# A change to a kernel

A Trainium2 kernel in Tile. Each change is traced through the code before it is run; then its result is given, and at the end why.

## The inputs

From the reference program:

~~~python
D_MODEL = 2048
BATCH = 1
SEQ = 256
DEPTH = 2
HEAD_DIM = 128
MIX_WIDTH = D_MODEL
GDN_HEADS = MIX_WIDTH // (2 * HEAD_DIM)
GDN_WIDTH = GDN_HEADS * HEAD_DIM
LRU_WIDTH = MIX_WIDTH - GDN_WIDTH
LRU_BLOCK = HEAD_DIM
LRU_BLOCKS = LRU_WIDTH // LRU_BLOCK
FOX_HEADS = MIX_WIDTH // (2 * HEAD_DIM)
FOX_WIDTH = FOX_HEADS * HEAD_DIM
MOBA_HEADS = (MIX_WIDTH - FOX_WIDTH) // HEAD_DIM
MOBA_WIDTH = MOBA_HEADS * HEAD_DIM
CONV_WIDTH = 4
GDN_CHUNK = 64
LRU_C = 8.0
FOX_Q_BLOCK = 128
MOBA_BLOCK = 256
MOBA_TOPK = 3
MOBA_Q_CHUNK = 16
ROPE_THETA = 500000.0
ROPE_DIM = HEAD_DIM // 4
D_FF = ((8 * D_MODEL + 3 * 256 - 1) // (3 * 256)) * 256
NORM_EPS = 1e-6
N_EVEN = (DEPTH + 1) // 2
N_ODD = DEPTH // 2
AB_SIZES = (GDN_WIDTH, GDN_WIDTH, GDN_WIDTH, GDN_WIDTH, GDN_HEADS, GDN_HEADS, LRU_WIDTH, LRU_WIDTH)
AB_IN = 4 * GDN_WIDTH + 2 * GDN_HEADS + 2 * LRU_WIDTH
CD_SIZES = (FOX_WIDTH, FOX_WIDTH, FOX_WIDTH, FOX_HEADS, MOBA_WIDTH, MOBA_WIDTH, MOBA_WIDTH)
~~~

The reference program's inputs, by name, type and shape:

~~~text
x: float32 [1, 256, 2048]
ab_norm: float32 [1, 2048]
ab_w_in: float32 [1, 2048, 6160]
ab_conv_qkv: float32 [1, 4, 3072]
ab_a_log: float32 [1, 8]
ab_dt_bias: float32 [1, 8]
ab_out_norm: float32 [1, 128]
ab_lru_conv_w: float32 [1, 4, 1024]
ab_lru_conv_b: float32 [1, 1024]
ab_lru_wa: float32 [1, 8, 128, 128]
ab_lru_ba: float32 [1, 1024]
ab_lru_wx: float32 [1, 8, 128, 128]
ab_lru_bx: float32 [1, 1024]
ab_lru_lambda: float32 [1, 1024]
ab_w_out: float32 [1, 2048, 2048]
cd_norm: float32 [1, 2048]
cd_w_in: float32 [1, 2048, 6152]
cd_f_bias: float32 [1, 8]
cd_w_out: float32 [1, 2048, 2048]
ffn_norm: float32 [2, 2048]
ffn_w_gate: float32 [2, 2048, 5632]
ffn_w_up: float32 [2, 2048, 5632]
ffn_w_down: float32 [2, 5632, 2048]
final_norm: float32 [2048]
~~~

## The kernel

This version passes the check below. Parts that the changes do not touch are left out, as marked.

~~~python
import concourse.bass as bass
from concourse import mybir
from concourse.mybir import dt
F32, F32R, I32 = dt.float32, dt.float32r, dt.int32
AF = mybir.ActivationFunctionType
ALU = mybir.AluOpType
AX = mybir.AxisListType
PSUM = bass.MemoryType.PSUM
D = 2048
T = 256
NK = D // 128
NH = 8
FF = 5632
NJ = FF // 128
NB = FF // 512
EPS = 1e-6
SCALE = 128 ** -0.5
_COLS = [("n0", 16), ("n1", 16), ("n2", 16), ("n3", 16), ("cq", 96), ("cl", 32), ("clb", 8),
         ("lba", 8), ("lbx", 8), ("lam", 8), ("on", 1), ("alog", 8), ("dtb", 8), ("fb", 8)]
COL, _o = {}, 0
for _n, _w in _COLS:
    COL[_n] = (_o, _o + _w)
    _o += _w
NCOL = _o
_TABS = [("ident", 128), ("e16", 16), ("e8", 8), ("ones", 128), ("vm", 128), ("u", 128), ("mz", 128), ("mneg", 128), ("mb", 128),
         ("ml", 32), ("i16", 16), ("half", 2)]
TAB, _o = {}, 0
for _n, _w in _TABS:
    TAB[_n] = (_o, _o + _w)
    _o += _w
NTAB = _o
NTAB0 = 280
HB = 8
class Phase:
    def tile(self, *a, **k):
        return self.pool.tile(*a, **k)
def body(tc, A, out):
    nc = tc.nc
    PE, S, V, G = nc.tensor, nc.scalar, nc.vector, nc.gpsimd
    from contextlib import ExitStack
    es = ExitStack()
    pool = lambda name, bufs, **kw: es.enter_context(tc.tile_pool(name=name, bufs=bufs, **kw))
    cst = pool("cst", 1)
    res = pool("res", 1)
    wr = pool("wr", 3)
    wh = pool("wh", 4)
    wl = pool("wl", 3)
    acc = pool("acc", 4, space=PSUM)
    msp = pool("msp", 4, space=PSUM)
    mx, ogp, fp = Phase(), Phase(), Phase()
    loads, more = [0], []
    def phase(mixer):
        st = ExitStack()
        sub = lambda name, bufs: st.enter_context(tc.tile_pool(name=name, bufs=bufs))
        ogp.pool = sub("og" if mixer else "hid", 3 if mixer else 1)
        if not mixer:
            fp.pool = sub("fp", 1)
        mx.pool = sub("mx" if mixer else "fx", 1)
        more[:] = [] if mixer else [1]
        loads[0] = -12
        return st
    def ms(shape, name):
        return msp.tile(shape, F32, tag="ms", name=name)
    h = res.tile([128, 2, D], F32, name="h")
    X = res.tile([128, NK, 2, T], F32R, name="X", tag="X")
    tab = cst.tile([128, NTAB], F32, name="tab")
    col = cst.tile([128, NCOL], F32, name="col")
    nc.scalar.dma_start(col[:, 0:16], A["col"][:, 0:16])
    wz = tab[:, 0:256]
    V.memset(wz, 0.0)
    S.activation(wz[:, 0:1], wz[:, 1:2], AF.Copy)
    Pz = ms([128, 256], "Pz")
    for _ in range(3):
        PE.matmul(Pz, wz[:, 128:256], wz[:, 0:256], start=True, stop=True)
    tb = {n: tab[:, a:b] for n, (a, b) in TAB.items()}
    cl = {n: col[:, a:b] for n, (a, b) in COL.items()}
    def rsqrt(y, x, tmp):
        V.tensor_scalar(out=tmp.bitcast(I32), in0=x.bitcast(I32), scalar1=1, scalar2=None, op0=ALU.logical_shift_right)
        V.tensor_scalar(out=y.bitcast(I32), in0=tmp.bitcast(I32), scalar1=-1, scalar2=0x5F3759DF,
                        op0=ALU.mult, op1=ALU.add)
        for _ in range(3):
            V.tensor_tensor(out=tmp, in0=y, in1=y, op=ALU.mult)
            V.scalar_tensor_tensor(out=tmp, in0=tmp, scalar=-0.5, in1=x, op0=ALU.mult, op1=ALU.mult)
            V.scalar_tensor_tensor(out=y, in0=tmp, scalar=1.5, in1=y, op0=ALU.add, op1=ALU.mult)
    def log1p_exp_negabs(y, x, n, name):
        u = mx.tile([128, n], F32, name=name + "_u", tag="sm", bufs=12)
        z = mx.tile([128, n], F32, name=name + "_z", tag="sm", bufs=12)
        z2 = mx.tile([128, n], F32, name=name + "_z2", tag="sm", bufs=12)
        V.scalar_tensor_tensor(out=u, in0=x, scalar=-1.0, in1=x, op0=ALU.mult, op1=ALU.min)
        S.activation(u, u, AF.Exp)
        yield
        V.tensor_scalar_add(z, u, 2.0)
        V.reciprocal(z, z)
        V.tensor_tensor(out=z, in0=z, in1=u, op=ALU.mult)
        V.tensor_tensor(out=z2, in0=z, in1=z, op=ALU.mult)
        V.tensor_scalar(out=y, in0=z2, scalar1=2.0 / 19, scalar2=2.0 / 17, op0=ALU.mult, op1=ALU.add)
        for c in (15, 13, 11, 9, 7, 5, 3, 1):
            V.tensor_tensor(out=y, in0=y, in1=z2, op=ALU.mult)
            V.tensor_scalar_add(y, y, 2.0 / c)
        V.tensor_tensor(out=y, in0=y, in1=z, op=ALU.mult)
    tasks, done, turns = [], set(), [1]
    count = [0]
    def start(gen, pace=2):
        if next(gen, tasks) is not tasks:
            tasks.append([count[0], gen, pace])
    def step(t):
        tasks.remove(t)
        if next(t[1], tasks) is not tasks:
            tasks.append([count[0], *t[1:]])
    def run(gen):
        while True:
            try:
                next(gen)
            except StopIteration as e:
                return e.value
    def need(what):
        while what not in done:
            step(tasks[0])
    def finish():
        while tasks:
            step(tasks[0])
    def tick():
        count[0] += 1
        n = 0
        odd = not more and count[0] % 2
        for t in list(tasks)[::turns[0]]:
            if count[0] - t[0] >= t[2] and n < (2 if more else 4) and not (odd and t[2] > 1):
                step(t)
                n += 1
    def load(src):
        loads[0] += 1
        if more and loads[0] > 0 and loads[0] % 7 in (1, 3, 5, 6):
            raw = mx.tile([128, 1024], F32, name="raw4", tag="raw4", bufs=4)
        else:
            raw = wr.tile([128, 1024], F32, name="raw")
        nc.sync.dma_start(raw, src)
        return raw
    def split(raw):
        hi = wh.tile([128, 1024], F32R, name="whi")
        lo = wl.tile([128, 1024], F32R, name="wlo")
        S.copy(hi, raw)
        V.tensor_sub(lo, raw, hi.bitcast(F32))
        return hi, lo
    def unit(src):
        return split(load(src))
    def wstat(src, wide=False, mid=None, spare=False):
        n = 2 if wide else 1
        P = ms([128, n, T], "Pw") if spare else acc.tile([128, n, T], F32, name="Pw", tag="acc")
        for u in range(2):
            hi, lo = (t.rearrange("p (k n) -> p k n", n=128) for t in unit(src[u]))
            for kk in range(8):
                k = 8 * u + kk
                if wide:
                    PE.matmul(P.rearrange("p a b -> p (a b)"), hi[:, kk], X[:, k].rearrange("p a b -> p (a b)"),
                              start=k == 0, stop=False)
                else:
                    PE.matmul(P[:, 0], hi[:, kk], X[:, k, 0], start=k == 0, stop=False)
                    PE.matmul(P[:, 0], hi[:, kk], X[:, k, 1], start=False, stop=False)
                PE.matmul(P[:, 0], lo[:, kk], X[:, k, 0], start=False, stop=k == NK - 1)
            if u == 1 and mid:
                mid()
            tick()
        return P if wide else P[:, 0]
    def first(src, n, w):
        xt = ogp.tile([128, NK, T], F32, name="xt", tag="og")
        rawb = ogp.tile([128, 4, 1024], F32, name="rawb", tag="og")
        raws = [h[:, u // 2, u % 2 * 1024:u % 2 * 1024 + 1024] for u in range(4)] + [rawb[:, u] for u in range(4)]
        Ps = [acc.tile([128, T], F32, name="Pw", tag="acc") for _ in range(n)]
        xload = lambda a, b: nc.sync.dma_start(xt[:, a:b], A["xt"][:, a:b])
        for u, raw in enumerate(raws):
            sv = src[:, 2 * u:2 * u + 2].rearrange("p k n -> p (k n)")
            if u == 0:
                for k in range(2):
                    xload(k, k + 1)
                    nc.sync.dma_start(raw[:, k * 512:k * 512 + 512], sv[:, k * 512:k * 512 + 512])
                continue
            xload(2 * u, 2 * u + 2)
            nc.sync.dma_start(raw, sv)
            if u == 5:
                nc.sync.dma_start(tab[:, 0:NTAB0], A["tab"][:, 0:NTAB0])
                nc.sync.dma_start(col[:, 16:], A["col"][:, 16:])
        for u, raw in enumerate(raws):
            hi = wh.tile([128, 1024], F32R, name="whi")
            lo = wl.tile([128, 1024], F32R, name="wlo")
            parts = [(0, 1), (1, 2)] if u == 0 else [(0, 2)]
            for a, b in parts:
                for k in range(2 * u + a, 2 * u + b):
                    S.activation(X[:, k, 0], xt[:, k], AF.Copy, scale=w[:, k:k + 1])
                    V.scalar_tensor_tensor(out=X[:, k, 1], in0=xt[:, k], scalar=w[:, k:k + 1], in1=X[:, k, 0].bitcast(F32),
                                           op0=ALU.mult, op1=ALU.subtract)
                c = slice(512 * a, 512 * b)
                S.copy(hi[:, c], raw[:, c])
                V.tensor_sub(lo[:, c], raw[:, c], hi[:, c].bitcast(F32))
                for k in range(2 * u + a, 2 * u + b):
                    for i, P in enumerate(Ps):
                        ws = slice((k % 2 * n + i) * 128, (k % 2 * n + i + 1) * 128)
                        PE.matmul(P, hi[:, ws], X[:, k, 0], start=k == 0, stop=False)
                        PE.matmul(P, hi[:, ws], X[:, k, 1], start=False, stop=False)
                        PE.matmul(P, lo[:, ws], X[:, k, 0], start=False, stop=k == NK - 1)
            if u % 2:
                tc.keep_in_program_order(S.activation(xt[:, 2 * u - 2:2 * u + 2], xt[:, 2 * u - 2:2 * u + 2], AF.Square))
        return Ps, xt
    def squares(sq):
        add = lambda a, b: V.tensor_tensor(out=sq[:, a], in0=sq[:, a], in1=sq[:, b], op=ALU.add)
        add(slice(0, 4), slice(4, 8))
        add(slice(8, 12), slice(12, 16))
        yield
        for a, n in ((8, 4), (2, 2), (1, 1)):
            add(slice(0, n), slice(a, a + n))
        yield
        P = ms([128, 2], "Prs")
        for t in range(2):
            PE.matmul(P[:, t:t + 1], sq[:, 0, t * 128:(t + 1) * 128], tb["ones"][:, 0:1], start=True, stop=True)
        rstd(P)
    def scaled(P, name, scale=1.0, tag="t1", bufs=5):
        a = mx.tile([128, T], F32, name=name, tag=tag, bufs=bufs)
        S.copy(a, P[:, 1])
        V.tensor_tensor(out=a, in0=P[:, 0], in1=a, op=ALU.add)
        if scale == 1.0:
            V.tensor_tensor(out=a, in0=a, in1=nrm["rb"], op=ALU.mult)
        else:
            V.scalar_tensor_tensor(out=a, in0=a, scalar=scale, in1=nrm["rb"], op0=ALU.mult, op1=ALU.mult)
        return a
    def xstat(xk, srcs, tail=0):
        Ps = [acc.tile([128, 512], F32, name=f"Px{t}", tag="acc") for t in range(2)]
        n = len(srcs) * 2
        held = []
        for u, src in enumerate(srcs):
            w = [t.rearrange("p (k n) -> p k n", n=512) for t in unit(src)]
            held.append((u, w))
            if u < len(srcs) - tail:
                todo, held = [(u, w, (0, 1))], []
            elif u < len(srcs) - 1:
                continue
            else:
                todo = [(*x, (t,)) for t in range(2) for x in held]
            for u1, (hi, lo), tt in todo:
                for kk in range(2):
                    k = 2 * u1 + kk
                    x = xk(k)
                    for t in tt:
                        ts = slice(t * 128, (t + 1) * 128)
                        PE.matmul(Ps[t], x[:, 0, ts], hi[:, kk], start=k == 0, stop=False)
                        PE.matmul(Ps[t], x[:, 0, ts], lo[:, kk], start=False, stop=False)
                        PE.matmul(Ps[t], x[:, 1, ts], hi[:, kk], start=False, stop=k == n - 1)
            tick()
        return Ps
    ssp = res.tile([128, 2, 4], F32, name="ssp")
    nrm = {}
    def sumsq(g, *ts):
        for t in ts or range(2):
            j = (mx.tile([128, 1024], F32, name="junk", tag="T", bufs=3)[:, 0:512] if more else
                 mx.tile([128, 512], F32, name="junk", tag="t2", bufs=4))
            S.activation(j, h[:, t, g * 512:(g + 1) * 512], AF.Square, accum_out=ssp[:, t, g:g + 1])
    def to_x(g, w, late=False):
        if late:
            yield
        for kt in range(4 * g, 4 * g + 4):
            P = ms([128, T], "Pt")
            for t in range(2):
                PE.transpose(P[:, t * 128:(t + 1) * 128], h[:, t, kt * 128:(kt + 1) * 128], tb["ident"])
            S.activation(X[:, kt, 0], P, AF.Copy, scale=w[:, kt:kt + 1])
            V.scalar_tensor_tensor(out=X[:, kt, 1], in0=P, scalar=w[:, kt:kt + 1], in1=X[:, kt, 0].bitcast(F32),
                                   op0=ALU.mult, op1=ALU.subtract)
    def rstd(P=None):
        x = mx.tile([128, 2], F32, name="rx", tag="sm", bufs=12)
        tmp = mx.tile([128, 2], F32, name="rt", tag="sm", bufs=12)
        rs = res.tile([128, 2], F32, name="rs", tag="rs", bufs=2)
        if P is None:
            V.tensor_reduce(out=x, in_=ssp, axis=AX.X, op=ALU.add)
            P = x
        V.tensor_scalar(out=x, in0=P, scalar1=1.0 / D, scalar2=EPS, op0=ALU.mult, op1=ALU.add)
        rsqrt(rs, x, tmp)
        nrm["rs"] = rs
    def rstd_rows():
        rs = nrm["rs"]
        dg = mx.tile([128, 2, 128], F32, name="dg", tag="t1", bufs=5)
        P = ms([128, 2, 128], "Prb")
        for t in range(2):
            V.tensor_scalar_mul(dg[:, t], tb["ident"], rs[:, t:t + 1])
            PE.matmul(P[:, t], tb["ones"], dg[:, t], start=True, stop=True)
        rb = res.tile([128, T], F32, name="rb", tag="rb", bufs=1)
        S.copy(rb, P.rearrange("p a b -> p (a b)"))
        nrm["rb"] = rb
    def out_proj(xk, srcs4, then=None, tail=0):
        for g in range(4):
            Ps = xstat(xk, srcs4(g), tail if g == 3 else 0)
            for t in range(2):
                hs = h[:, t, g * 512:(g + 1) * 512]
                V.tensor_tensor(out=hs, in0=Ps[t], in1=hs, op=ALU.add)
            if then:
                then(g)
    def norm_then(w):
        def f(g):
            sumsq(g)
            start(to_x(g, w, late=True))
            if g == 3:
                finish()
        return f
    def total(a, b, name):
        t = mx.tile([128, 1024], F32, name=name, tag="T", bufs=3)
        V.tensor_tensor(out=t, in0=a, in1=b, op=ALU.add)
        hi = fp.tile([128, 1024], F32R, name="thi", tag="thi", bufs=2)
        lo = fp.tile([128, 1024], F32R, name="tlo", tag="tlo", bufs=2)
        S.copy(hi, t)
        V.tensor_sub(lo, t, hi.bitcast(F32))
        return t, (hi, lo)
    def combine(x4):
        f = mx.tile([128, 4, T], F32, name="cf", tag="T", bufs=3)
        c = mx.tile([128, 4, 2, 128], F32, name="cc4", tag="T", bufs=3)
        r = fp.tile([128, 2, 4, 2, 128], F32R, name="comb", tag="comb", bufs=3)
        V.tensor_tensor(out=f, in0=x4[:, :, 0].bitcast(F32), in1=x4[:, :, 1].bitcast(F32), op=ALU.add)
        a11, a21, a12, a22 = (f[:, 2 * j:2 * j + 2, t * 128:(t + 1) * 128] for j in range(2) for t in range(2))
        for i, (x, y) in enumerate(((a21, a22), (a21, a11), (a22, c[:, 1]), (a12, c[:, 2]))):
            V.tensor_tensor(out=c[:, i], in0=x, in1=y, op=ALU.subtract)
        S.copy(r[:, 0], c)
        V.tensor_tensor(out=r[:, 1], in0=c, in1=r[:, 0].bitcast(F32), op=ALU.subtract)
        return r
    class Bank:
        def __init__(self, t, n):
            self.t, self.n, self.i = t, n, 0
        def add(self, A, B):
            hi, lo = (t.rearrange("p (k n) -> p k n", n=512) for t in B)
            for kk in range(2):
                xh, xl = A(kk)
                PE.matmul(self.t, xh, hi[:, kk], start=self.i == kk == 0, stop=False)
                PE.matmul(self.t, xh, lo[:, kk], start=False, stop=False)
                PE.matmul(self.t, xl, hi[:, kk], start=False, stop=kk == 1 and self.i == self.n - 1)
            self.i += 1
    def block(src, x, comb, nd, hooks, tail=0, lead=2):
        plain = [(i, u) for m in range(nd) if m not in comb for u in (2 * m, 2 * m + 1) for i in range(2)]
        n, ns = len(plain) // 2, len(comb)
        F = [[Bank(acc.tile([128, 512], F32, name=f"F{t}{i}", tag="acc"), n + (ns if t * i == 0 else 0)) for i in range(2)]
             for t in range(2)]
        M = [Bank(ms([128, 512], f"M{j}"), ns) for j in range(4)] if ns else []
        def xs(k, t):
            return [x(k)[:, j, t * 128:(t + 1) * 128] for j in range(2)]
        def seven(m):
            c = comb[m]()
            cx = lambda i: lambda kk: [c[:, j, i, kk] for j in range(2)]
            q = lambda j, t: lambda kk: xs(4 * m + 2 * j + kk, t)
            b11 = load(src(0, 2 * m))
            M[0].add(q(0, 0), split(b11))
            yield
            b12 = load(src(1, 2 * m))
            t, w = total(b11, b12, "T1")
            M[1].add(cx(0), w)
            yield
            b22 = load(src(1, 2 * m + 1))
            F[0][1].add(cx(3), split(b22))
            yield
            M[3].add(cx(1), total(b12, b22, "T3")[1])
            yield
            t, w = total(t, b22, "T2")
            M[2].add(cx(2), w)
            yield
            b21 = load(src(0, 2 * m + 1))
            F[0][0].add(q(1, 0), split(b21))
            yield
            F[1][0].add(q(1, 1), total(t, b21, "T4")[1])
            yield
        def ends():
            c1, v, w5, w7 = (mx.tile([128, 512], F32, name=f"e{i}", tag=f"e{i}", bufs=1) for i in range(4))
            S.copy(c1, M[0].t)
            for o, a, b, op in ((v, M[2], c1, ALU.subtract), (w5, M[1], v, ALU.add), (v, M[3], v, ALU.add), (w7, M[3], w5, ALU.add)):
                V.tensor_tensor(out=o, in0=a.t, in1=b, op=op)
            return [[c1, w5], [v, w7]]
        sevens = [s for m in comb for s in [seven(m)] for _ in range(7)]
        trail = 3 if ns == 1 and nd > 3 else 2
        gaps = max(len(plain) - lead - trail, 1)
        held, e, k = [], None, 0
        for j, (i, u) in enumerate(plain):
            if j in hooks:
                hooks[j]()
            w = unit(src(i, u))
            held.append((i, u, w))
            if j < len(plain) - tail:
                todo, held = [(*held[0], (0, 1))], []
            elif j < len(plain) - 1:
                continue
            else:
                todo = [(*y, (t,)) for t in range(2) for y in held]
            for i1, u1, w1, tt in todo:
                for t in tt:
                    F[t][i1].add(lambda kk: xs(2 * u1 + kk, t), w1)
            tick()
            while k < len(sevens) and k < (j - lead + 2) * len(sevens) // gaps:
                next(sevens[k])
                k += 1
                if k == len(sevens):
                    e = ends()
        return [[y.t for y in f] for f in F], e
    def ffn(L, then, fin=None):
        gu, dn = A[f"gu{L}"], A[f"dn{L}"]
        todo, cx, ch = [], {}, {}
        def turn():
            Ps = []
            for hid, j, t, a in todo:
                P = ms([128, 4, 128], "Ph")
                for i in range(4):
                    PE.transpose(P[:, i], a[:, i * 128:(i + 1) * 128], tb["ident"])
                Ps.append((P, hid[:, 4 * j:4 * j + 4, :, t * 128:(t + 1) * 128]))
            todo.clear()
            for P, d in Ps:
                S.copy(d[:, :, 0], P)
                V.tensor_tensor(out=d[:, :, 1], in0=P, in1=d[:, :, 0].bitcast(F32), op=ALU.subtract)
        b = 0
        for groups in ((0, 2, 2, 2), (2, 2, 2, 2), (2, 2, 2)):
            piece = len(groups)
            hid = ogp.tile([128, 16, 2, T], F32R, name="hid", tag="hid")
            late = {4: lambda hid=hid: ch.update({0: combine(hid[:, 0:4])})}
            for j in range(piece):
                hooks = {2: turn} if todo else {}
                if b == 0:
                    hooks[5] = lambda: cx.update({0: combine(X[:, 0:4])})
                    hooks[8] = rstd
                    hooks[10] = lambda: cx.update({1: combine(X[:, 4:8])})
                if j == 1 and piece == 3:
                    hooks.update(late)
                F, e = block(lambda i, u: gu[b, u, i], lambda k: X[:, k], {m: lambda m=m: cx[m] for m in range(groups[j])}, 4, hooks)
                a = [fp.tile([128, 512], F32, name=f"fa{t}", tag="fa", bufs=2) for t in range(2)]
                for t in range(2):
                    if e:
                        V.tensor_tensor(out=a[t], in0=F[t][0], in1=e[t][0], op=(ALU.add, ALU.subtract)[t])
                    S.activation(a[t], a[t] if e else F[t][0], AF.Silu, scale=nrm["rs"][:, t:t + 1])
                for t in range(2):
                    if e:
                        V.tensor_tensor(out=e[t][1], in0=F[t][1], in1=e[t][1], op=ALU.add)
                    V.scalar_tensor_tensor(out=a[t], in0=e[t][1] if e else F[t][1], scalar=nrm["rs"][:, t:t + 1], in1=a[t],
                                           op0=ALU.mult, op1=ALU.mult)
                    todo.append((hid, j, t, a[t]))
                b += 1
            u0 = 2 * (b - piece)
            for p in range(2):
                end = b == NB and p == 1
                hooks = {2: turn} if todo else {}
                if p == 0 and piece == 4:
                    hooks.update(late)
                F, e = block(lambda i, u: dn[2 * p + i, u0 + u], lambda k: hid[:, k], {0: lambda: ch[0]}, piece, hooks,
                             3 if end and fin else 0, 5 if 4 in hooks else 2)
                hs = [[h[:, t, (2 * p + i) * 512:(2 * p + i + 1) * 512] for i in range(2)] for t in range(2)]
                for t in range(2):
                    for i in range(2):
                        V.tensor_tensor(out=e[t][i], in0=hs[t][i], in1=e[t][i], op=ALU.subtract if t > i else ALU.add)
                for t in range(2):
                    for i in range(2):
                        V.tensor_tensor(out=hs[t][i], in0=F[t][i], in1=e[t][i], op=ALU.add)
                    if end and fin:
                        fin(t)
                if b == NB and not (end and fin):
                    then(2 * p)
                    then(2 * p + 1)
    def small_proj(src, n):
        raw = mx.tile([128, NK, n], F32, name="sraw", tag="t1", bufs=5)
        nc.sync.dma_start(raw, src)
        yield
        w = mx.tile([128, NK, 2, n], F32R, name="sw2", tag="t2", bufs=4)
        S.copy(w[:, :, 0], raw)
        V.tensor_sub(w[:, :, 1], raw, w[:, :, 0].bitcast(F32))
        yield
        P = ms([2 * n, 2 * T], "Ps")
        for k in range(NK):
            PE.matmul(P, w[:, k].rearrange("p a b -> p (a b)"), X[:, k].rearrange("p a b -> p (a b)"),
                      start=k == 0, stop=k == NK - 1)
        sp = mx.tile([2 * n, 2, T], F32, name="sp", tag="t2", bufs=4)
        S.copy(sp.rearrange("p a b -> p (a b)"), P)
        yield
        Q = ms([128, 2, n], "Psq")
        e = tb[f"e{n}"][0:2 * n]
        for t in range(2):
            for i in range(2):
                PE.matmul(Q[:, t], sp[:, i, t * 128:(t + 1) * 128], e, start=i == 0, stop=i == 1)
        o = mx.tile([128, 2, n], F32, name="so", tag="so", bufs=1)
        for t in range(2):
            V.tensor_scalar_mul(o[:, t], Q[:, t], nrm["rs"][:, t:t + 1])
        return o
    def conv(P, w, bias=None):
        x = mx.tile([128, T], F32, name="cx", tag="cx", bufs=2)
        if len(P.shape) == 3:
            S.copy(x, P[:, 1])
            V.tensor_tensor(out=x, in0=P[:, 0], in1=x, op=ALU.add)
            P = x
        V.tensor_tensor(out=x, in0=P, in1=nrm["rb"], op=ALU.mult)
        c = mx.tile([128, T], F32, name="cv", tag="cv", bufs=4)
        if bias is None:
            S.activation(c, x, AF.Copy, scale=w[:, 3:4])
        else:
            S.activation(c, x, AF.Identity, scale=w[:, 3:4], bias=bias)
        for i in range(1, 4):
            V.scalar_tensor_tensor(out=c[:, i:], in0=x[:, 0:T - i], scalar=w[:, 3 - i:4 - i], in1=c[:, i:],
                                   op0=ALU.mult, op1=ALU.add)
        return c
    def mixer0():
        W = A["w0w"]
        beta = mx.tile([128, 2, NH], F32, name="beta")
        gg = mx.tile([128, 2, NH], F32, name="gg")
        eG = mx.tile([128, 2, 2, NH], F32, name="eG")
        neG = mx.tile([128, NH], F32, name="neG")
        def gates():
            ba = yield from small_proj(A["w0s"], 16)
            S.activation(beta, ba[:, :, 0:NH], AF.Sigmoid)
            ea = mx.tile([128, NH], F32, name="ea")
            S.activation(ea, cl["alog"], AF.Exp)
            xa = mx.tile([128, 2, NH], F32, name="xa", tag="sm", bufs=12)
            for t in range(2):
                V.tensor_tensor(out=xa[:, t], in0=ba[:, t, NH:], in1=cl["dtb"], op=ALU.add)
            xaf, ggf = (t.rearrange("p a b -> p (a b)") for t in (xa, gg))
            yield from log1p_exp_negabs(ggf, xaf, 16, "sp")
            V.scalar_tensor_tensor(out=ggf, in0=xaf, scalar=0.0, in1=ggf, op0=ALU.max, op1=ALU.add)
            for t in range(2):
                V.scalar_tensor_tensor(out=gg[:, t], in0=gg[:, t], scalar=-1.0, in1=ea, op0=ALU.mult, op1=ALU.mult)
            for _ in range(3):
                yield
            Pc = ms([128, 2, 16], "Pcum")
            PE.matmul(Pc[:, 0], tb["u"], ggf, start=True, stop=True)
            PE.matmul(Pc[:, 1], tb["vm"], ggf, start=True, stop=True)
            S.activation(eG.rearrange("p a b c -> p a (b c)"), Pc, AF.Exp)
            V.tensor_scalar_mul(neG, eG[:, 0, 1], -1.0)
            done.add("gates")
        c8 = mx.tile([128, 8], F32, name="c8")
        def lru_rate():
            nl = mx.tile([128, 16], F32, name="nl", tag="nl", bufs=1)[:, 0:8]
            V.tensor_scalar_mul(nl, cl["lam"], -1.0)
            yield from log1p_exp_negabs(c8, nl, 8, "sl")
            V.scalar_tensor_tensor(out=c8, in0=nl, scalar=0.0, in1=c8, op0=ALU.max, op1=ALU.add)
            V.tensor_scalar_mul(c8, c8, 8.0)
            done.add("rate")
        lsc = []
        HS = mx.tile([128, 8, T], F32, name="HS", tag="hs", bufs=1)
        def lru_tile(n, P, lw):
            R, XI = lsc[0][:, 0], lsc[0][:, 1]
            xc = conv(P, cl["cl"][:, 4 * n:4 * n + 4], cl["clb"][:, n:n + 1])
            yield
            Pg = ms([128, 2, T], "Pgate")
            PE.matmul(Pg[:, 0], lw[:, 0], xc, start=True, stop=True)
            PE.matmul(Pg[:, 1], lw[:, 1], xc, start=True, stop=True)
            S.activation(R[:, n], Pg[:, 0], AF.Sigmoid, bias=cl["lba"][:, n:n + 1])
            S.activation(XI[:, n], Pg[:, 1], AF.Sigmoid, bias=cl["lbx"][:, n:n + 1])
            S.activation(R[:, n], R[:, n], AF.Copy, scale=c8[:, n:n + 1])
            V.tensor_tensor(out=XI[:, n], in0=XI[:, n], in1=xc, op=ALU.mult)
            done.add(f"lru{n}")
        def lru_scan():
# ... lines 543 to 545 left out
            R, XI = lsc[0][:, 0], lsc[0][:, 1]
            halves = [(slice(None), slice(None), slice(a, a + 128)) for a in (0, 128)]
            for b in halves:
                S.activation(HS[b], R[b], AF.Tanh)
                yield
            for b in halves:
                S.activation(R[b], R[b], AF.Exp, scale=-1.0)
                yield
            for n in range(0, 10, 2):
                if n < 8:
                    a2 = mx.tile([128, 2, T], F32, name="a2", tag="t2", bufs=4)
# ... lines 557 to 560 left out
                yield
            for b in halves:
                S.activation(HS[b], HS[b], AF.Sqrt)
                yield
# ... lines 565 to 574 left out
        def head_conv(hd, i, P, dst):
            c = conv(P, cl["cq"][:, 4 * (8 * i + hd):4 * (8 * i + hd) + 4])
            if dst is None:
                S.activation(c, c, AF.Silu)
                return c
            for ch in range(2):
                S.activation(dst[ch], c[:, ch * 128:(ch + 1) * 128], AF.Silu)
        def pair_task(pr):
# ... lines 583 to 586 left out
            x, tmp, r = (mx.tile([128, 2, 2, 2], F32, name=f"ss{i}", tag="sm", bufs=12) for i in range(3))
            decs = []
            for j, hd in enumerate(hds):
                qk = qks[hd]
                sq = mx.tile([128, 2, 2, 128], F32, name="sq", tag="t2", bufs=4)
                vg = mx.tile([128, 2, 128], F32, name="vg", tag="t1", bufs=5)
# ... lines 593 to 603 left out
                dec = mx.tile([128, 2, 128], F32, name="dec", tag="t1", bufs=5)
# ... lines 605 to 609 left out
            if h0 == 0:
                cols[gr] = mx.tile([128, 4, 2, 4], F32, name="cc", tag="cc", bufs=2)
# ... lines 612 to 617 left out
            for hh, (hd, dec) in enumerate(zip(hds, decs), h0):
# ... lines 619 to 622 left out
                vt = mx.tile([128, 2, 128], F32, name="vt", tag="vt", bufs=HB)
                kt = mx.tile([128, 128], F32, name="kt", tag="kt", bufs=HB)
# ... lines 625 to 632 left out
                if hh == 0:
                    mats[gr] = ogp.tile([128, 4, 8, 128], F32, name="gsc", tag="og")
# ... lines 635 to 647 left out
        def group_task(gr):
# ... lines 649 to 653 left out
            Xi = mx.tile([128, 8, 32], F32, name="Xi", tag="xi", bufs=1)
            Vc = mx.tile([128, 8, 32], F32, name="Vc", tag="t1", bufs=5)
            L = mx.tile([128, 8, 16], F32, name="L16", tag="l16", bufs=3)
            Xs = mx.tile([128, 8, 16], F32, name="X16", tag="l16", bufs=3)
            tmp = mx.tile([128, 8, 16], F32, name="tmp16", tag="l16", bufs=3)
            def to_px():
                for q in range(4):
                    s = slice(32 * q, 32 * q + 32)
                    V.transpose(out=Px[s, :, s], in_=Xi[s])
# ... lines 663 to 669 left out
            for l in range(1, 15):
# ... lines 671 to 674 left out
                V.tensor_tensor(out=Xs[:, :, 0:n], in0=Xs[:, :, 0:n], in1=tmp[:, :, 0:n], op=ALU.subtract)
                if l % 2 == 0 and l < 14:
                    yield
            for i in range(2):
# ... lines 679 to 687 left out
            V1 = mx.tile([128, 8, 32], F32, name="V1", tag="t1", bufs=5)
# ... lines 689 to 698 left out
            V1 = mx.tile([128, 8, 32], F32, name="V3", tag="t1", bufs=5)
# ... lines 700 to 710 left out
            for a, b in pairs:
                V.tensor_scalar_mul(Px[a, :, b], P2[a], -1.0)
            Sst, outs = None, []
            cc = cols[gr]
            for ch in range(2):
                z = [heads[hd][1][:, ch] for hd in hds]
                yield
                if ch == 1:
                    zt = mx.tile([128, 4, 128], F32, name="zv", tag="t2", bufs=4)
# ... lines 720 to 730 left out
                y = mx.tile([128, 4, 128], F32, name="y", tag="t2", bufs=4)
# ... lines 732 to 734 left out
                c1 = mx.tile([128, 4, 128], F32, name="c1", tag="t2", bufs=4)
# ... lines 736 to 744 left out
                if ch == 0:
                    PS = ms([128, 4, 128], "PS")
                    for hh, hd in enumerate(hds):
                        PE.matmul(PS[:, hh], heads[hd][2], y[:, hh], start=True, stop=True)
                    Sst = mx.tile([128, 4, 128], F32, name="Sst", tag="Sst", bufs=1)
# ... lines 750 to 753 left out
                o = mx.tile([128, 4, 128], F32, name="orw", tag="orw", bufs=2)
# ... lines 755 to 766 left out
            so = mx.tile([128, 2, 4], F32, name="sso", tag="sm", bufs=12)
            for ch, o in enumerate(outs):
                for hh in range(4):
                    j = mx.tile([128, 128], F32, name="junk2", tag="t2", bufs=4)
                    S.activation(j, o[:, hh], AF.Square, accum_out=so[:, ch, hh:hh + 1])
            yield
            r2 = mx.tile([128, 2, 4], F32, name="rq4b", tag="sm", bufs=12)
            r3 = mx.tile([128, 2, 4], F32, name="rq4c", tag="sm", bufs=12)
# ... lines 775 to 784 left out
            if gr == 0:
                mats["O"] = ogp.tile([128, 8, 2, T], F32R, name="Od", tag="og")
            yield
            for ch, o in enumerate(outs):
                PT = ms([128, 4, 128], "PT")
# ... lines 790 to 793 left out
                V.scalar_tensor_tensor(out=d[:, :, 1], in0=PT, scalar=cl["on"][:, 0:1], in1=d[:, :, 0].bitcast(F32),
                                       op0=ALU.mult, op1=ALU.subtract)
            done.add(f"group{gr}")
        def zproj(zg):
            Ps = xstat(lambda k: X[:, k], [A["w0x"][zg, u] for u in range(8)])
            if zg == 1:
                need("group0")
            zsil = mx.tile([128, 2, 512], F32, name="zsil", tag="zs", bufs=1)
            for t in range(2):
                S.activation(zsil[:, t], Ps[t], AF.Silu, scale=nrm["rs"][:, t:t + 1])
            zs[zg] = zsil
        waiting, qks, vals = [], {}, {}
        def convs(n):
            for hd, which, P in [waiting.pop(0) for _ in waiting[:n]]:
                if hd not in qks:
                    qks[hd] = [mx.tile([128, 2, 128], F32, name=f"qk{ch}", tag=f"qk{ch}", bufs=(4, HB)[ch]) for ch in range(2)]
                c = head_conv(hd, (1, 0, 2)[which], P, [q[:, which] for q in qks[hd]] if which < 2 else None)
                if which == 2:
                    vals[hd] = c
                elif which == hd % 2 == 1:
                    start(pair_task(hd // 2))
        def ready():
            rstd_rows()
            start(gates())
# ... lines 818 to 822 left out
        for n, o in enumerate(order[4:]):
            waiting.append((*o, wstat(tile_of(*o), True, mid=ready if n == 1 else None, spare=n < 3)))
            if n == 0:
                nc.sync.dma_start(tab[:, NTAB0:], A["tab"][:, NTAB0:])
                start(lru_rate())
                continue
            if n >= 8 and n < 12:
                nc.sync.dma_start(h[:, :, (n - 8) * 512:(n - 7) * 512], A["x"][:, :, (n - 8) * 512:(n - 7) * 512])
            convs(2)
            if o == (NH - 1, 2):
                convs(8)
            if o[1] == 2 and o[0] % 4 == 3:
                start(group_task(o[0] // 4))
        lsc.append(ogp.tile([128, 2, 8, T], F32, name="lsc", tag="og"))
        for n in range(8):
            lw = mx.tile([128, 2, 128], F32, name="lw", tag="t1", bufs=5)
# ... lines 839 to 843 left out
        Ol = ogp.tile([128, 8, 2, T], F32R, name="Ol", tag="og")
# ... lines 845 to 856 left out
    def mixer1():
        W = A["w1w"]
        lf = mx.tile([128, 2, NH], F32, name="lf")
        lw = mx.tile([128, 2, 40], F32, name="lfw")
        nf = mx.tile([40, 3, 128], F32R, name="nf", tag="Sst", bufs=1)
        def forget():
            ff = yield from small_proj(A["w1s"], 8)
            xf = mx.tile([128, 2, NH], F32, name="xf", tag="nl", bufs=1)
# ... lines 865 to 882 left out
        rope = mx.tile([32, 2, T], F32, name="rope", tag="zs", bufs=1)
        nc.sync.dma_start(rope, A["rope"])
        vv = ogp.tile([128, 2, 2, 1024], F32, name="vv", tag="og")
        Of = ogp.tile([128, 8, 2, T], F32R, name="Of", tag="og")
        Om = ogp.tile([128, 8, 2, T], F32R, name="Om", tag="og")
        def values(i):
            for g in range(2):
                Ps = xstat(lambda k: X[:, k], [A["w1x"][2 * i + g, u] for u in range(8)])
                if i == g == 0:
                    rstd()
                    start(forget(), 1)
                for t in range(2):
                    V.tensor_scalar_mul(vv[:, i, t, g * 512:(g + 1) * 512], Ps[t], nrm["rs"][:, t:t + 1])
        def attend(i, hd, q, k, O):
            if i == 0:
                sel = mx.tile([40, 128], F32R, name="sel", tag="kt", bufs=HB)
# ... lines 899 to 904 left out
            for dst, qs, ks in ((sc[:, 0], slice(0, 128), slice(0, 128)), (wide, slice(128, 256), slice(0, 256))):
                PE.matmul(dst, q[:, qs], k[:, ks], start=i == 1, stop=i == 1 or dst is wide)
            p = mx.tile([128, 3, 128], F32, name="pr", tag="t2", bufs=4)
            m = mx.tile([128, 2], F32, name="mxx", tag="sm", bufs=12)
            s = mx.tile([128, 2], F32, name="sxx", tag="sm", bufs=12)
# ... lines 910 to 921 left out
            PT = ms([128, 3, 128], "PpT")
            for b in range(3):
                PE.transpose(PT[:, b], p[:, b], tb["ident"])
            pt = mx.tile([128, 3, 128], F32, name="pt", tag="t2", bufs=4)
# ... lines 926 to 934 left out
        def qk_head(i, hd):
            r = []
            for which in range(2):
                t = scaled(wstat(W[16 * i + 2 * hd + which], True), "qkt", SCALE if which == 0 else 1.0, "vt", HB)
                if i == 1:
                    sw = mx.tile([32, T], F32, name="sw", tag="t1", bufs=5)
                    V.stream_shuffle(sw, t[0:32], rot)
                    V.tensor_tensor(out=sw, in0=sw, in1=rope[:, 1], op=ALU.mult)
                    V.tensor_tensor(out=t[0:32], in0=t[0:32], in1=rope[:, 0], op=ALU.mult)
                    V.tensor_tensor(out=t[0:32], in0=t[0:32], in1=sw, op=ALU.add)
                r.append(t)
            return r
        turns[0] = -1
        for i, O in ((0, Of), (1, Om)):
# ... lines 949 to 968 left out
    def first_half(g):
        if g == 0:
            fo.append(res.tile([128, 3, D], F32, name="fin", tag="X"))
            nc.sync.dma_start(fo[0][:, 2], A["fw"].to_broadcast([128, D]))
        sumsq(g)
        for t in range(2):
            V.tensor_tensor(out=fo[0][:, t, cs[g]], in0=h[:, t, cs[g]], in1=fo[0][:, 2, cs[g]], op=ALU.mult)
        if g == 1:
            V.tensor_reduce(out=part, in_=ssp[:, :, 0:2], axis=AX.X, op=ALU.add)
            V.tensor_scalar(out=part, in0=part, scalar1=1.0 / D, scalar2=EPS, op0=ALU.mult, op1=ALU.add)
            S.activation(pre, part, AF.Sqrt)
# ... lines 980 to 985 left out
        V.scalar_tensor_tensor(out=z, in0=ssp[:, t, 2:3], scalar=1.0 / D, in1=part[:, t:t + 1], op0=ALU.mult, op1=ALU.add)
        V.scalar_tensor_tensor(out=x, in0=ssp[:, t, 3:4], scalar=1.0 / D, in1=z, op0=ALU.mult, op1=ALU.add)
        S.activation(y, x, AF.Sqrt)
        V.reciprocal(y, y)
        V.tensor_tensor(out=z, in0=y, in1=y, op=ALU.mult)
        V.scalar_tensor_tensor(out=z, in0=z, scalar=-0.5, in1=x, op0=ALU.mult, op1=ALU.mult)
        V.scalar_tensor_tensor(out=y, in0=z, scalar=1.5, in1=y, op0=ALU.add, op1=ALU.mult)
# ... lines 993 to 998 left out
    part, pre, xf, yf, zf = (res.tile([128, 2], F32, name=f"fin{i}") for i in range(5))
# ... lines 1000 to 1002 left out
def layout(inputs):
    import numpy as np
    I = {k: np.asarray(v) for k, v in inputs.items()}
    f = np.float32
    ca = np.ascontiguousarray
    def wtiles(w, cols):
        return ca(np.stack([w[:, c:c + 128].reshape(-1, 128, 128).reshape(2, 8, 128, 128).transpose(0, 2, 1, 3).reshape(2, 128, -1)
                            for c in cols]))
    def xgroups(w, cols):
        return ca(np.stack([w[:, c:c + 512].reshape(-1, 2, 128, 512).transpose(0, 2, 1, 3).reshape(-1, 128, 1024)
                            for c in cols]))
    r = {}
# ... lines 1015 to 1051 left out
    j32 = np.arange(32)
    ml = (i[:, None] // 16 % 2 == j32[None] // 16) & (j32[None] % 16 < i[:, None] % 16)
    half = 16
    inv = 500000.0 ** (-np.arange(half) / half)
    ang = np.arange(T)[None, :] * inv.astype(f)[:, None].astype(np.float64)
    cos, sin = np.cos(ang), np.sin(ang)
    r["rope"] = ca(np.stack([np.concatenate([cos, cos]), np.concatenate([-sin, sin])], 1).astype(f))
    t = dict(ident=np.eye(128), ones=np.ones((128, 128)), vm=i[:, None] > i[None], u=i[:, None] <= i[None],
             mz=np.zeros((128, 128)), mneg=np.where(i[None] <= i[:, None], 0.0, -1e30),
             mb=(b16[:, None] + 1 == b16[None]) & (b16[:, None] % 2 == 0),
             ml=ml, i16=i[:, None] % 16 == np.arange(16)[None], half=b16[:, None] % 2 == np.arange(2)[None],
             e16=i[:, None] % 16 == np.arange(16)[None], e8=i[:, None] % 8 == np.arange(8)[None],
             )
    r["tab"] = ca(np.concatenate([np.asarray(t[n], f) for n, _ in _TABS], 1))
    return r
def kernel(**inputs):
    import numpy as np
# ... lines 1069 to 1073 left out
    A = {n: nc.dram_tensor(f"in_{n}", a.shape, dt.from_np(a.dtype), kind="ExternalInput").ap() for n, a in arrays.items()}
    out = nc.dram_tensor("out_h", (128, 2, D), F32, kind="ExternalOutput").ap()
    with _tile.TileContext(nc) as tc:
        body(tc, A, out)
    r = _run(nc, [{f"in_{n}": a for n, a in arrays.items()}], core_ids=[0])
    return np.ascontiguousarray(r.results[0]["out_h"].transpose(1, 0, 2).reshape(1, T, D))
~~~

## The check

Each version is built for the chip and then run in the instruction-level simulator with its race detector on. The run must end, and the outputs must be finite and agree with the reference within bounds. A version can fail by a data race, a semaphore race, a deadlock, NaN or inf, wrong values, a read of memory that it has not written, or a refusal by the build. The simulator fills memory that was never written with NaN and refuses most reads of bytes that still belong to an earlier tile. Tile gives a tile its slot at its first write; tiles of one tag take their slots in the order in which the code first writes them, while other ready work may be reordered; a deadlock over slots is found when the kernel is built.

## Change 1, to the kernel above

~~~diff
--- before.py
+++ after.py
@@ -129,8 +129,8 @@
                 n += 1
     def load(src):
         loads[0] += 1
-        if more and loads[0] > 0 and loads[0] % 7 in (1, 3, 5, 6):
-            raw = mx.tile([128, 1024], F32, name="raw4", tag="raw4", bufs=4)
+        if more and loads[0] > 0 and loads[0] % 8 in (1, 3, 4, 6, 7):
+            raw = mx.tile([128, 1024], F32, name="raw4", tag="raw4", bufs=5)
         else:
             raw = wr.tile([128, 1024], F32, name="raw")
         nc.sync.dma_start(raw, src)
@@ -249,7 +249,7 @@
     nrm = {}
     def sumsq(g, *ts):
         for t in ts or range(2):
-            j = (mx.tile([128, 1024], F32, name="junk", tag="T", bufs=3)[:, 0:512] if more else
+            j = (mx.tile([128, 1024], F32, name="junk", tag="T", bufs=2)[:, 0:512] if more else
                  mx.tile([128, 512], F32, name="junk", tag="t2", bufs=4))
             S.activation(j, h[:, t, g * 512:(g + 1) * 512], AF.Square, accum_out=ssp[:, t, g:g + 1])
     def to_x(g, w, late=False):
@@ -297,17 +297,19 @@
             if g == 3:
                 finish()
         return f
-    def total(a, b, name):
-        t = mx.tile([128, 1024], F32, name=name, tag="T", bufs=3)
-        V.tensor_tensor(out=t, in0=a, in1=b, op=ALU.add)
+    def halves(t):
         hi = fp.tile([128, 1024], F32R, name="thi", tag="thi", bufs=2)
         lo = fp.tile([128, 1024], F32R, name="tlo", tag="tlo", bufs=2)
         S.copy(hi, t)
         V.tensor_sub(lo, t, hi.bitcast(F32))
-        return t, (hi, lo)
+        return hi, lo
+    def total(a, b, name):
+        t = mx.tile([128, 1024], F32, name=name, tag="T", bufs=2)
+        V.tensor_tensor(out=t, in0=a, in1=b, op=ALU.add)
+        return t, halves(t)
     def combine(x4):
-        f = mx.tile([128, 4, T], F32, name="cf", tag="T", bufs=3)
-        c = mx.tile([128, 4, 2, 128], F32, name="cc4", tag="T", bufs=3)
+        f = mx.tile([128, 4, T], F32, name="cf", tag="T", bufs=2)
+        c = mx.tile([128, 4, 2, 128], F32, name="cc4", tag="T", bufs=2)
         r = fp.tile([128, 2, 4, 2, 128], F32R, name="comb", tag="comb", bufs=3)
         V.tensor_tensor(out=f, in0=x4[:, :, 0].bitcast(F32), in1=x4[:, :, 1].bitcast(F32), op=ALU.add)
         a11, a21, a12, a22 = (f[:, 2 * j:2 * j + 2, t * 128:(t + 1) * 128] for j in range(2) for t in range(2))
@@ -344,13 +346,12 @@
             yield
             b12 = load(src(1, 2 * m))
             t, w = total(b11, b12, "T1")
+            G.dma_start(b12, src(1, 2 * m + 1), accum_op=ALU.add)
             M[1].add(cx(0), w)
             yield
             b22 = load(src(1, 2 * m + 1))
             F[0][1].add(cx(3), split(b22))
             yield
-            M[3].add(cx(1), total(b12, b22, "T3")[1])
-            yield
             t, w = total(t, b22, "T2")
             M[2].add(cx(2), w)
             yield
@@ -358,6 +359,8 @@
             F[0][0].add(q(1, 0), split(b21))
             yield
             F[1][0].add(q(1, 1), total(t, b21, "T4")[1])
+            yield
+            M[3].add(cx(1), halves(b12))
             yield
         def ends():
             c1, v, w5, w7 = (mx.tile([128, 512], F32, name=f"e{i}", tag=f"e{i}", bufs=1) for i in range(4))
~~~

### Trace

1. The diff, in order.
   - `load`: the modulus goes from 7 to 8 and the set to (1, 3, 4, 6, 7); tag `raw4` goes from 4 to 5 slots. The rest goes to `wr`, 3 slots.
   - `sumsq`: `junk`, tag `T`, 3 to 2 slots.
   - `total` is divided: new `halves(t)` writes `thi`/`tlo` (2 slots each); `total` keeps its `T` tile, 2 slots.
   - `combine`: `cf` and `cc4`, both tag `T`, 2 slots.
   - `seven`: an accumulating DMA on `G` adds b22's DRAM bytes into `b12`; the T3 stage goes; a final stage `M[3].add(cx(1), halves(b12))` is added with a yield.

2. Space. Each `raw4` tile is 1024 fp32, 4096 bytes per partition, so +4096. The largest `T` tile is 1024 fp32: `cf` is 4 x 256, `cc4` is 4 x 2 x 128, `junk` and the totals are 1024. One slot fewer is -4096. Both tags live in `mx.pool`, and the `T` tiles and `raw4` are used only when `more` is set. Net growth is 0 bytes.

3. The accumulating DMA. Is it legal? It is fp32 to fp32, DRAM to SBUF, issued from GpSimd; the Trainium skill's DMA page ties accumulation to SWDGE, which is that queue. The source `src(1, 2 * m + 1)` is the address that `load` uses for b22. Its destination `b12` was written by `nc.sync.dma_start(raw, src)`. The same page warns that an accumulate reads its destination and writes it later, so the earlier DMA's semaphore must be waited for. Here `total(b11, b12, "T1")` reads `b12` before the accumulate in code; the accumulate is a write after that read, and Tile tracks it through the tile's access history. `halves(b12)` then reads after the accumulate. The ordering is closed by these tracked dependencies.

4. Arithmetic. Old T3 was b12 + b22; the new `b12` holds b12 + b22. `M[3]` receives `cx(1)` against it as before. T1 was formed from the old `b12`, and T2 takes T1 + b22. Does `M[3]` still get `ns` adds before `ends()`? Yields in the new `seven`: M0, T1, b22, T2, b21, T4, M3, which is 7, agreeing with `for _ in range(7)`. The M3 add occurs before the seventh yield, and `ends()` is called after the last step, so all banks are complete.

5. Raw slot lifetimes. `b12` is now kept from stage 2 to stage 7. Per seven, b22 and b21 are loaded within that span, plus plain units. One long-lived tile per seven leaves at least 2 free slots of 3 in `wr`, or 4 of 5 in `raw4`, if slots come from a free pool. The language of a slot allocator handing out free slots supports this, so nothing here is shown to block.

6. Tag `T` within one seven. T1 takes slot one. T2 takes slot two and reads T1; T1 is then free after its `halves` and T2's add. T4 takes that slot and reads T2. The peak is two, so a lone seven fits.

7. Tag `T` in `combine` alone. `f` is written first, then `c` by four subtractions that read `f`: both are alive together, because `f` is last read by `c`'s writes. `c[:, 1]` and `c[:, 2]` are not inputs that alter the count. The peak is two, so `combine` needs both slots, with no other `T` tile live.
   Question: is any `combine` run while a seven holds T1 or T2?

8. `combine` at b == 0. Hooks 5 and 10 run in the block with `groups[0]` = 0 in the first triple, thus `comb` is empty and there are no sevens. Closed.

9. `late` in the dn block, piece 4. The condition `p == 0 and piece == 4` gives `hooks` key 4, so `lead` = 5. nd = 4, comb = {0}, plain = 3 x 4 = 12, ns = 1, trail = 3, gaps = 12 - 5 - 3 = 4. Steps allowed after unit j: (j - 3) * 7 // 4. At j = 3 that is 0; at j = 4 it is 1, but the hook at j = 4 runs before the loop's `next`. So no seven has begun and no `T` tile is live. The two slots suffice there.

10. `late` in the gu block, piece 3. `if j == 1 and piece == 3: hooks.update(late)` applies in the third triple (2, 2, 2), where `groups[1]` = 2. The call passes `4, hooks` and leaves `lead` = 2. comb = {0, 1}, so plain covers m = 2, 3: 8 units. ns = 2, trail = 2, gaps = 8 - 2 - 2 = 4, and `sevens` has 14 entries. Steps allowed after unit j: j * 14 // 4.
    - j = 0: 0. j = 1: 3. j = 2: 7. j = 3: 10. j = 4: 14.
    - Entries 0 to 6 are seven(0); 7 to 13 are seven(1).
    - When unit 4 begins, entries 0 to 9 have run. Entries 7, 8 and 9 are seven(1)'s M0, T1 and b22 stages.
    So at hook 4, seven(1) has made T1 and not yet T2.

11. The slots at that hook. seven(0)'s T1, T2 and T4 are all past their last reads in code. seven(1)'s T1 holds one slot: its remaining reader is `t, w = total(t, b22, "T2")`, entry 10, which runs in the generator loop after unit 4. Then `combine(hid[:, 0:4])` writes `f`, taking the second slot. Its next first write is `c[:, 0]`. Both slots are held: T1 by its pending T2 reader, `f` by the subtractions writing `c`.

12. Can another order escape? T2's tile would need a slot too, and it comes after `f` and `c` in the code. Tiles of one tag are first written in code order, so T2 cannot overtake `c`. `c` waits for either T1's release, which waits for T2's write, which waits for `c`; or for `f`'s release, which waits for writes to `c`. That is a cycle on every schedule. With the former three slots, T1, `f` and `c` occupied exactly three, and the third slot closed it.

13. Remaining places. `sumsq` under `more` uses one short-lived `junk`, at the end of a phase, with no long holder; one slot is enough. `thi`/`tlo` with 2 slots gain no extra use, only a changed position.

14. Weighing. The accumulate is ordered, the sums are right, and the space is unchanged. The third-triple gu block at j = 1 needs three `T` slots at once and has two. That is certain on every schedule and is found while the kernel is built, before any numeric comparison. The forecast is a slot deadlock.

Verdict before the run: it deadlocks (chance of passing: 3 in 100).

### Result

The version deadlocked.

~~~text
DeadlockException: Deadlock detected!
Tile fin_19497 (needed by I-19498, InstDMACopy from kernel.py::975) is waiting for a slot of tag 'X' of pool 'res' (bufs=1); all of that tag's slots are held by X_77.
Tile cc4_9358 (needed by I-9361, InstTensorTensor from kernel.py::317) is waiting for a slot of tag 'T' of pool 'fx' (bufs=2); all of that tag's slots are held by T1_9332, cf_9357.
Tile raw_9722 (needed by I-9723, InstDMACopy from kernel.py::136) is waiting for a slot of tag 'raw' (without tag= or offset=, a tile's tag is its name) of pool 'wr' (bufs=3); all of that tag's slots are held by raw_9560, raw_9601, raw_9683.
Tile wlo_9551 (needed by I-9553, InstTensorTensor from kernel.py::142) is waiting for a slot of tag 'wlo' (without tag= or offset=, a tile's tag is its name) of pool 'wl' (bufs=3); all of that tag's slots are held by wlo_9461, wlo_9515, wlo_9533.
Tile F10_9506 (needed by I-9524, InstMatmult from kernel.py::328) is waiting for a slot of tag 'acc' of pool 'acc' (bufs=4); all of that tag's slots are held by F00_9504, F01_9140, F10_9141, F11_9142.
Tile raw4_9631 (needed by I-9632, InstDMACopy from kernel.py::136) is waiting for a slot of tag 'raw4' (without tag= or offset=, a tile's tag is its name) of pool 'fx' (bufs=5); all of that tag's slots are held by raw4_9330, raw4_9345, raw4_9397, raw4_9548, raw4_9575.
Tile whi_9577 (needed by I-9579, InstTensorCopy from kernel.py::141) is waiting for a slot of tag 'whi' (without tag= or offset=, a tile's tag is its name) of pool 'wh' (bufs=4); all of that tag's slots are held by whi_9460, whi_9514, whi_9532, whi_9550.
If the tiles on a line above must be live at the same time, raise bufs= for their tag or give some of them another tag.
  line 1079, in kernel: with _tile.TileContext(nc) as tc:
~~~

## Trying a fix

Steps 10 to 12 found it. `cc4_9358` waits for tag `T` of pool `fx` (bufs=2), held by `T1_9332` and `cf_9357`, because the reduced count no longer fits `late` at unit 4. A repair must run that `combine` between the two sevens, after `turn`, without adding space.

~~~diff
--- before.py
+++ after.py
@@ -420,5 +420,5 @@
                     hooks[10] = lambda: cx.update({1: combine(X[:, 4:8])})
                 if j == 1 and piece == 3:
-                    hooks.update(late)
+                    hooks[3] = late[4]
                 F, e = block(lambda i, u: gu[b, u, i], lambda k: X[:, k], {m: lambda m=m: cx[m] for m in range(groups[j])}, 4, hooks)
                 a = [fp.tile([128, 512], F32, name=f"fa{t}", tag="fa", bufs=2) for t in range(2)]
~~~

Before unit 3 exactly 7 of the 14 steps have run: the first seven is past its `T` reads and the second has not begun, so `cf` and `cc4` fit two slots. `turn` at unit 2 has already written `hid[:, 0:4]`. Space and the down-projection's `lead` stay unchanged. The accumulating DMA and the longer life of `b12`, at most three raw tiles at once, remain the untested risks. Chance of passing: 85 in 100.

The patched version passed the check.

The run confirms that moving this one `combine` removes the cycle, and that the sums and the accumulating DMA pass; the patched version was not run on a chip. The patch cures the fault, keeps the whole change and gives up only the old place of the hook. "must run that `combine` between the two sevens" is too strong: from unit 5 on, all 14 entries have run. "at most three raw tiles at once" holds in code order only; the message shows eight held.

## Why change 1 failed

The deciding rule is Tile's: a tile takes its slot at its first write, and tiles of one tag are first written in code order, so a later total cannot overtake a tile of `combine` that waits. The second seven's first total is still to be read at that hook, while `combine` needs two slots of its own. Before the change, `bufs=3` supplied the third.

On a chip. The build stops while the instructions are being ordered, so no program exists and nothing reaches a chip.

The trace in hindsight. The cause was reached. Step 10 decided it with the count of entries run at hook 4, and steps 11 and 12 closed the cycle.

Step 8 is false in "in the first triple": that tuple is `(0, 2, 2, 2)`, four entries; its conclusion stands, since the first entry is 0. The wording "third triple" in steps 10 and 14 has the same slip: `(2, 2, 2)` is the third tuple and the only triple; the counts there are right.

Step 5 rested on a guess: "leaves at least 2 free slots of 3" counts only `b12`, while `b22` too is held across a yield until T2. The message shows `raw` and `raw4` full, yet does not show them as a cause. The patched version leaves those slot counts as they are and passed. The build of the failing version stopped before anything ran, so that failure settles neither the sums nor the accumulate; the patched version keeps both and passed the check.

To carry over. When a tag's slots are cut, run the interleaving schedule at every hook that takes tiles of that tag, counting tiles whose last reader is issued only after the hook.
